# A change to a kernel

A Trainium2 kernel in Tile for eight cores. Each change is traced through the code before it is run; then its result is given, and at the end why.

## The inputs

From the reference program:

~~~python
D_MODEL = 1024
BATCH = 1
SEQ = 512
DEPTH = 2
HG_HEADS = 4
HG_DIM = 64
HG_WIDTH = HG_HEADS * HG_DIM
HG_CHUNK = 64
ATT_HEADS = 4
ATT_DIM = 64
ATT_WIDTH = ATT_HEADS * ATT_DIM
IDX_HEADS = 8
IDX_DIM = 64
TOPK_MAX = 256
Q_BLOCK = 128
ROPE_THETA = 10000.0
SSM_HEADS = 8
SSM_HEADDIM = 64
SSM_WIDTH = SSM_HEADS * SSM_HEADDIM
SSM_GROUPS = 2
SSM_STATE = 128
SSM_CONV = 4
SSM_CHUNK = 128
CONV_CH = SSM_WIDTH + 2 * SSM_GROUPS * SSM_STATE
MIX_WIDTH = HG_WIDTH + ATT_WIDTH + SSM_WIDTH
IN_SPLITS = (HG_WIDTH, HG_WIDTH, HG_WIDTH, HG_WIDTH,
             ATT_WIDTH, ATT_DIM, ATT_DIM, IDX_HEADS * IDX_DIM, IDX_DIM, IDX_HEADS,
             SSM_WIDTH, CONV_CH, SSM_HEADS)
IN_WIDTH = (4 * HG_WIDTH + ATT_WIDTH + 2 * ATT_DIM + IDX_HEADS * IDX_DIM + IDX_DIM + IDX_HEADS
            + SSM_WIDTH + CONV_CH + SSM_HEADS)
D_FF = 2816
EPS = 1e-6
NEG_BIG = -1e30
kernel_name = "hybrid_hgrn2_dsa_ssd_macaron_adaln"
~~~

The reference program's inputs, by name, type and shape, before any split over the cores:

~~~text
x: bfloat16 [1, 512, 1024]
c: bfloat16 [1, 1024]
w_ada: bfloat16 [2, 1024, 9216]
b_ada: bfloat16 [2, 9216]
norm_g: bfloat16 [2, 3, 1024]
w_ffn_gu: bfloat16 [2, 2, 1024, 5632]
w_ffn_down: bfloat16 [2, 2, 2816, 1024]
w_in: bfloat16 [2, 1024, 3536]
w_out: bfloat16 [2, 1024, 1024]
lb_logits: bfloat16 [2, 256]
hg_norm_g: bfloat16 [2, 256]
idx_k_norm_g: bfloat16 [2, 64]
idx_k_norm_b: bfloat16 [2, 64]
conv_w: bfloat16 [2, 4, 1024]
conv_b: bfloat16 [2, 1024]
dt_bias: bfloat16 [2, 8]
a_log: bfloat16 [2, 8]
d_skip: bfloat16 [2, 8]
ssm_norm_g: bfloat16 [2, 512]
final_norm_g: bfloat16 [1024]
~~~

## The kernel

This version passes the check below. Parts that the changes do not touch are left out, as marked.

~~~python
import numpy as np
import ml_dtypes
import concourse.bass as bass
from concourse import mybir
BF = mybir.dt.bfloat16
F32 = mybir.dt.float32
U16 = mybir.dt.uint16
AF = mybir.ActivationFunctionType
OP = mybir.AluOpType
AX = mybir.AxisListType
ET = mybir.EngineType
D = 1024
NT = 512
R = 8
TO = 64
DFF = 2816
FL = 352
MT = ((0, 128), (128, 128), (256, 96))
EPS = 1e-6
NEG = -1e30
NIT = 8
STOP = 9
LEVELS = (64, 32, 16, 8, 4, 2, 1)
GRP = [list(range(8))]
def input_shard_spec():
    m = ("core_a", "core_b", "hbm")
    return {
        "x": (None, m, None),
        "c": (None, m),
        "w_ada": (None, m, None),
        "w_ffn_down": (None, None, m, None),
    }
def _consts():
# ... lines 34 to 36 left out
    def add(name, a):
        nonlocal off
        full = np.zeros((128, a.shape[1]), np.float32)
        full[: a.shape[0]] = a
        cols[name] = (off, a.shape[1])
        parts.append(full)
        off += a.shape[1]
    i128 = np.eye(128, dtype=np.float32)
    add("ident", i128)
    add("o1024", np.full((128, 128), 1.0 / 1024, np.float32))
    rot = np.zeros((128, 128), np.float32)
# ... lines 48 to 63 left out
    t = np.arange(128)[None, :]
    add("tones", np.concatenate([(s <= t).astype(np.float32), np.ones((128, 384), np.float32)], 1))
    add("dneg", np.where(s <= t, 0.0, NEG).astype(np.float32))
    dup = np.zeros((64, 128), np.float32)
# ... lines 68 to 70 left out
    add("i2", np.tile(np.eye(64, dtype=np.float32), (2, 2)))
# ... lines 72 to 95 left out
    rope = np.stack([np.tile(np.cos(ang), (4, 1)), np.tile(np.sin(ang), (4, 1))], 1).astype(np.float32)
# ... lines 97 to 100 left out
def kernel(tc, ins, outs):
    nc = tc.nc
    V, S, P, T, Q = nc.vector, nc.scalar, nc.gpsimd, nc.tensor, nc.sync
# ... lines 104 to 114 left out
    with es, nc.allow_non_contiguous_dma("small loads"), nc.allow_low_precision("bf16 activations"):
        K = es.enter_context(tc.sbuf_pool(name="keep", bufs=1))
        W = es.enter_context(tc.sbuf_pool(name="wts", bufs=1))
        B2 = es.enter_context(tc.sbuf_pool(name="work2", bufs=2))
        B1 = es.enter_context(tc.sbuf_pool(name="work1", bufs=1))
        PS = es.enter_context(tc.psum_pool(name="ps", bufs=4))
        PSS = es.enter_context(tc.psum_pool(name="pss", bufs=1))
        PSN = es.enter_context(tc.psum_pool(name="psn", bufs=1))
        PS2 = es.enter_context(tc.psum_pool(name="ps2", bufs=1))
        def psum(shape=None, dt=F32):
            t = PS.tile([128, 512], F32, name="pst", tag="pst")
            return t
        gate = {"on": None}
        def ldma(out, in_):
            i = nc.sync.dma_start(out=out, in_=in_)
            if gate["on"] is not None:
                tc.add_manual_dep(
                    i.ins,
                    gate["on"].ins.name,
                    mybir.DependencyInfo(mybir.DependencyClass.Sync, mybir.DependencyReason.DATA),
                    reason="keeps the queue free for the exchanges",
                )
            return i
        xr = B1.tile([64, D], BF, name="xr", tag="t3")
        ldma(out=xr[:], in_=ins["x"][0, :, :])
        nfirst = 256
        cb = K.tile([128, cols["gt"][0] + 128], BF, name="cblob")
        ldma(out=cb[:, 0:nfirst], in_=d_blob[:, 0:nfirst])
        crow = K.tile([128, 1], BF, name="crow")
        ldma(out=crow[:], in_=ins["c"][0, :].unsqueeze(1))
        def load_ada(l, j):
            wa = B2.tile([128, 3072], BF, name="wada")
            ldma(out=wa[:], in_=ins["w_ada"][l, :, j * 3072 : (j + 1) * 3072])
            return wa
        wa0 = [load_ada(0, 0)]
        def C(name):
            if name == "triu":
                return C("tones")[:, 0:128]
            if name == "ones":
                return C("tones")[:, 128:256]
            o, n = cols[name]
            return cb[:, o : o + n]
        ident = C("ident")
        def load_gu(l, i):
            gu = B2.tile([128, 8, 2 * FL], BF, name="gu")
            src = ins["w_ffn_gu"][l, i].rearrange("(kt p) n -> p kt n", p=128)
            ldma(out=gu[:, :, 0:FL], in_=src[:, :, bass.ds(pid * FL, FL)])
            ldma(out=gu[:, :, FL : 2 * FL], in_=src[:, :, bass.ds(pid * FL + DFF, FL)])
            return gu
        def load_dn(l, i):
            dn = B2.tile([128, 3, D], BF, name="dn")
            sd = ins["w_ffn_down"][l, i]
            ldma(out=dn[:, 0:2, :], in_=sd[0:256, :].rearrange("(m p) n -> p m n", p=128))
            ldma(out=dn[0:96, 2, :], in_=sd[256:352, :])
            return dn
        def load_ffn(l, i):
            gu = load_gu(l, i)
            return gu, load_dn(l, i)
        def load_mix(l):
            w = ins["w_in"][l].rearrange("(kt p) n -> p kt n", p=128)
            wF = W.tile([128, 8, 640], BF, name="wF")
            wT = W.tile([128, 8, 98], BF, name="wT")
            wO = W.tile([128, 8, 1032], BF, name="wO")
            def ld(dst, o, n):
                ldma(out=dst, in_=w[:, :, bass.ds(o, n)])
# ... lines 180 to 192 left out
        def load_mix2(l):
            ld, wF, wO = mixrest[l]
            ld(wF[:, :, 256:320], pid * 64 + 2504, 64)
            ld(wF[:, :, 320:384], pid * 64 + 1992, 64)
            ld(wF[:, :, 384:512], gr * 128 + 3016, 128)
            ld(wF[:, :, 512:640], gr * 128 + 3272, 128)
            ld(wO[:, :, 776:1032], 768, 256)
        def load_out(l):
            woh = W.tile([96, 8, D], BF, name="woh")
            woa = W.tile([128, 2, D], BF, name="woa")
            wo = ins["w_out"][l]
            ldma(out=woh[64:96, :, :], in_=wo[0:256, :].rearrange("(r p) n -> p r n", p=32))
            ldma(out=woh[0:64, :, :], in_=wo[512:1024, :].rearrange("(r p) n -> p r n", p=64))
            ldma(out=woa[:], in_=wo[256:512, :].rearrange("(a p) n -> p a n", p=128))
            return woh, woa
        ffw = {}
        gu00 = load_gu(0, 0)
        st1 = K.tile([128, 128], BF, name="st1")
        ldma(out=st1[0:48, :], in_=ins["norm_g"].rearrange("l i (t p) -> (l i t) p", p=128))
        ldma(out=st1[48:56, :], in_=ins["final_norm_g"].rearrange("(t p) -> t p", p=128))
        stb = K.tile([72, 2, 128], BF, name="stb")
        ldma(out=stb[:], in_=ins["b_ada"].rearrange("l (t p) -> t l p", p=128))
        onesf = K.tile([128, 1], F32, name="onesf")
        V.memset(onesf[:], 1.0)
        ini = K.tile([128, 2], F32, name="ini")
        bisc = K.tile([128, NIT, 3], F32, name="bisc")
        for hf in range(2):
            rows = slice(64 * hf, 64 * hf + 64)
            for e in range(2):
                kv = 2 * e + hf + 1
                V.memset(ini[rows, e : e + 1], kv / 5.0)
                for it in range(NIT):
                    w0 = 0.2 ** (it + 1)
                    if e == 0:
                        P.memset(bisc[rows, it, 0:1], w0)
                    P.memset(bisc[rows, it, e + 1 : e + 2], kv * (w0 if it == NIT - 1 else w0 - w0 / 5))
        dgs = [K.tile([128, 4, 128], BF, name=f"dg{j}") for j in range(3)]
        dskd = K.tile([64, 64], BF, name="dskd")
        identf = K.tile([64, 64], F32, name="identf")
        V.tensor_copy(identf[:], ident[0:64, 0:64])
        epsc = K.tile([128, 1], F32, name="epsc")
        V.memset(epsc[:], EPS)
        def bc(ap, n):
            return ap.unsqueeze(2).to_broadcast([ap.shape[0], ap.shape[1], n])
        phase = {"set": None, "pre": None, "users": []}
        def dep(frm, to):
            tc.add_manual_dep(
                frm.ins, to.ins.name, mybir.DependencyInfo(mybir.DependencyClass.NoSync, mybir.DependencyReason.DATA), reason="act table"
            )
        def table(name):
            old = phase["users"]
            pre = S.preload_act_table_set(name)
            for u in old:
                dep(pre, u)
            phase.update(set=name, pre=pre, users=[])
        SETS = {
            AF.Exp: "natural_log_exp_and_others",
            AF.Ln: "natural_log_exp_and_others",
            AF.Silu: "silu_and_others",
        }
        def act(out, in_, func, **kw):
            need = SETS.get(func)
            if need is not None:
                assert phase["set"] == need, (func, phase["set"])
            i = S.activation(out, in_, func, **kw)
            if need is not None:
                dep(i, phase["pre"])
                phase["users"].append(i)
            return i
        EXPSET = "natural_log_exp_and_others"
        SILUSET = "silu_and_others"
        def rsqrt(ps, parts, n, tag):
            t = B1.tile([128, n], F32, name=tag)
            act(t[parts, :], ps, AF.Ln, bias=epsc[parts, :])
            act(t[parts, :], t[parts, :], AF.Exp, scale=-0.5)
            return t
        xT = K.tile([128, 8, TO], F32, name="xT")
        lastpe = [None]
        def keep_warm(n):
            p = PS2.tile([128, 1024], F32, name="ps2")
            for k in range(n):
                dep(T.matmul(p[:, 0:512], ident, C("tones"), start=True, stop=True), lastpe[0])
        def rstd_of_x():
            sq = B1.tile([128, 8, TO], BF, name="sq")
            for hf in range(2):
                act(sq[:, 4 * hf : 4 * hf + 4, :], xT[:, 4 * hf : 4 * hf + 4, :], AF.Square)
            ps = psum()
            for d in range(8):
                lastpe[0] = T.matmul(ps[:, 0:TO], C("o1024"), sq[:, d, :], start=d == 0, stop=d == 7)
            return rsqrt(ps[:, 0:TO], slice(0, 128), TO, "rsx")
        def allgather(mine, name, shape, dt):
            every = B1.tile([128, 8] + shape, dt, name=name)
            pat = "R p " + " ".join("abc"[: len(shape)])
            pat = pat + " -> S p R " + " ".join("abc"[: len(shape)])
            with tc.collective(replica_groups=GRP, shared_outs=[every[:]], sems=1) as cc:
                (rv,) = cc.sems
                n = cc.remote_dma_broadcast_einops(every[:], mine, remote_sem=rv, repeat=pat)
                cc.wait_inc(rv, n, acquire=[every[:]])
            return every
        class Pair:
            def __init__(self, shape, dt, names, repeat=None, rearrange=None, tiles=None):
                self.dst = tiles or [B1.tile(shape, dt, name=nm) for nm in names]
                self.kw = dict(repeat=repeat) if repeat else dict(rearrange=rearrange)
            def __enter__(self):
                self.blk = tc.collective(replica_groups=GRP, shared_outs=[t[:] for t in self.dst], sems=2)
                self.cc = self.blk.__enter__()
                self.sems = list(self.cc.sems)
                self.n = []
                return self
            def send(self, k, src):
                self.n.append(self.cc.remote_dma_broadcast_einops(self.dst[k][:], src, remote_sem=self.sems[k], **self.kw))
            def wait(self, k):
                self.cc.wait_inc(self.sems[k], self.n[k], acquire=[self.dst[k][:]])
            def __exit__(self, *a):
                if a[0] is None:
                    self.wait(0)
                    self.wait(1)
                return self.blk.__exit__(*a)
        AGP = "R p a b -> S p R a b"
        def alltoall(src, name, parts, f, dt):
            dst = B1.tile([parts, 8, f], dt, name=name)
            with tc.collective(replica_groups=GRP, shared_outs=[dst[:]], sems=1) as cc:
                (rv,) = cc.sems
                n = cc.remote_dma_broadcast_einops(dst[:], src[:], remote_sem=rv, rearrange="R p S f -> S p R f")
                cc.wait_inc(rv, n, acquire=[dst[:]])
            return dst
        class Behind:
            def __init__(self, eng, cur, key):
                self.eng, self.cur, self.key = eng, cur, key
            def __getattr__(self, name):
                f = getattr(self.eng, name)
                def g(*a, **k):
                    r_ = f(*a, **k)
                    if self.key in self.cur:
                        dep(r_, self.cur[self.key])
                    return r_
                return g
        table(EXPSET)
        sc_ = K.tile([128, 1], BF, name="silc")
        ce = K.tile([128, 2], F32, name="ce")
        act(ce[:, 0:1], crow[:], AF.Exp, scale=-1.0)
        V.tensor_scalar_add(ce[:, 1:2], ce[:, 0:1], 1.0)
        V.reciprocal(ce[:, 0:1], ce[:, 1:2])
        V.tensor_mul(sc_[:], ce[:, 0:1], crow[:])
        mod = K.tile([128, 2, 72], F32, name="mod")
        def ada_mv(l, wa, tag):
            n = 24 * len(wa)
            ps = psum()
            for j in range(n):
                T.matmul(ps[:, j : j + 1], wa[j // 24][:, (j % 24) * 128 : (j % 24 + 1) * 128], sc_[:], start=True, stop=True)
            pm = B1.tile([128, n], F32, name="pm" + tag)
            V.tensor_copy(pm[:], ps[:, 0:n])
            return allgather(pm[:], "evm" + tag, [n], F32)
        def ada_fin(l, ev, j0, n):
            red = V.tensor_reduce(mod[:, l, j0 : j0 + n], ev[:].rearrange("p r j -> p j r"), AX.X, OP.add)
            V.tensor_add(mod[:, l, j0 : j0 + n], mod[:, l, j0 : j0 + n], bada[:, l, j0 : j0 + n])
            return red
        evm0 = ada_mv(0, wa0[0:1], "a")
        ps = PS.tile([128, 1024], BF, name="pstb", tag="pst")
        for d in range(8):
            T.transpose(ps[:, d * TO : d * TO + TO], xr[:, d * 128 : (d + 1) * 128], ident[0:64, 0:64])
        V.tensor_copy(xT[:].rearrange("p d t -> p (d t)"), ps[:, 0:512])
        r0 = rstd_of_x()
        hx = B2.tile([128, 8, TO], BF, name="hown")
        with Pair([128, 8, 4, TO], BF, ("every0", "every1"), repeat=AGP) as pr_:
            for hf in range(2):
                ds_ = slice(4 * hf, 4 * hf + 4)
                V.tensor_mul(hx[:, ds_, :], xT[:, ds_, :], r0[:].unsqueeze(1).to_broadcast([128, 4, TO]))
                pr_.send(hf, hx[:, ds_, :])
        ev0 = pr_.dst
        ps = PS.tile([128, 1024], BF, name="pstb", tag="pst")
        T.transpose(ps[:, 0:56], st1[0:56, :], ident[0:56, 0:56])
        ng = K.tile([128, 56], F32, name="ng")
        V.tensor_copy(ng[:], ps[:, 0:56])
        bada = K.tile([128, 2, 72], F32, name="bada")
        for l in range(2):
            ps = PS.tile([128, 1024], BF, name="pstb", tag="pst")
            T.transpose(ps[:, 0:72], stb[:, l, :], ident[0:72, 0:72])
            V.tensor_copy(bada[:, l, :], ps[:, 0:72])
        Am = K.tile([128, 2, 3, 8], F32, name="Am")
        Gm = K.tile([128, 2, 3, 8], F32, name="Gm")
        def modprep(l, i):
            scl = mod[:, l, 24 * i + 8 : 24 * i + 16]
            V.scalar_tensor_tensor(Am[:, l, i, :], scl, 1.0, ng[:, (l * 3 + i) * 8 : (l * 3 + i) * 8 + 8], OP.add, OP.mult)
            V.tensor_scalar_mul(Gm[:, l, i, :], mod[:, l, 24 * i + 16 : 24 * i + 24], 1.0 if i == 1 else 0.5)
        gate["on"] = ada_fin(0, evm0, 0, 24)
        modprep(0, 0)
        st2 = K.tile([32, 2, 128], BF, name="st2")
        V.memset(st2[:], 0.0)
        hs = K.tile([1, 2, 3], BF, name="hs")
        lbrow = K.tile([1, 2, 64], BF, name="lbrow")
        smalls = [
            (lbrow[:], ins["lb_logits"][:, bass.ds(hd * 64, 64)].unsqueeze(0)),
            (st2[0:8, :, 0:64], ins["ssm_norm_g"].rearrange("l (r p) -> r l p", p=64)),
            (st2[0:8, :, 64:96], ins["hg_norm_g"].rearrange("l (r p) -> r l p", p=32)),
            (st2[25:26, :, 64:128], ins["idx_k_norm_g"][:, :].unsqueeze(0)),
            (st2[26:27, :, 64:128], ins["idx_k_norm_b"][:, :].unsqueeze(0)),
        ]
        for j, (o, n) in enumerate(((pid * 64, 64), (gr * 128 + 512, 128), (gr * 128 + 768, 128))):
            smalls.append((st2[8 + 5 * j : 12 + 5 * j, :, 0:n], ins["conv_w"].rearrange("l k c -> k l c")[:, :, bass.ds(o, n)]))
            smalls.append((st2[12 + 5 * j : 13 + 5 * j, :, 0:n], ins["conv_b"][:, :].unsqueeze(0)[:, :, bass.ds(o, n)]))
        for j, nm in enumerate(("dt_bias", "a_log", "d_skip")):
            smalls.append((hs[:, :, j : j + 1], ins[nm][:, bass.ds(pid, 1)].unsqueeze(0)))
        def some(n):
            for _ in range(min(n, len(smalls))):
                o_, i_ = smalls.pop(0)
                ldma(out=o_, in_=i_)
        ffw[0, 0] = (gu00, load_dn(0, 0))
        some(3)
        wa0.append(load_ada(0, 1))
        some(4)
        wa0.append(load_ada(0, 2))
        some(3)
        ldma(out=cb[:, nfirst:], in_=d_blob[:, nfirst:])
        some(2)
        ropo = K.tile([128, 2, TO], F32, name="ropo")
# ... lines 409 to 411 left out
        rope = K.tile([128, 2, NT], F32, name="rope")
        ldma(out=rope[:], in_=d_rope[:, :, :])
        some(9)
        mk = K.tile([128, 5, 128], U16, name="mk")
        clt = K.tile([128, 8, 128], BF, name="clt")
        cneg = K.tile([64, NT], BF, name="cneg")
        def load_consts():
            ldma(out=cneg[:], in_=d_cneg[bass.ds(pid * TO, TO), :])
            ldma(out=clt[:], in_=d_cl[:, :, :])
            ldma(out=mk[:], in_=d_masks[:, :, :])
        prm = K.tile([128, 2, 32], F32, name="prm")
        hsb = K.tile([128, 2, 3], F32, name="hsb")
        lbr = K.tile([128, 2, 256], F32, name="lbr")
        lbt = K.tile([128, 64], F32, name="lbt")
        def params(si):
            for l in range(2):
                ps = PS.tile([128, 1024], BF, name="pstb", tag="pst")
                dep(T.transpose(ps[:, 0:32], st2[:, l, :], ident[0:32, 0:32]), si)
                V.tensor_copy(prm[:, l, :], ps[:, 0:32])
                ps = psum()
                T.matmul(ps[:, 0:3], C("ones")[0:1, :], hs[:, l, :], start=True, stop=True)
                V.tensor_copy(hsb[:, l, :], ps[:, 0:3])
                act(hsb[:, l, 1:2], hsb[:, l, 1:2], AF.Exp)
                V.tensor_scalar_mul(hsb[:, l, 1:2], hsb[:, l, 1:2], -1.0)
            ps = psum()
            T.matmul(ps[:, 0:128], C("ones")[0:1, :], lbrow[:].rearrange("p a b -> p (a b)"), start=True, stop=True)
            V.tensor_copy(lbt[:], ps[:, 64:128])
            V.tensor_sub(lbt[:], ps[:, 0:64], lbt[:])
# ... lines 440 to 446 left out
        def norm_h(l, i):
            xa = B1.tile([128, 8, TO], F32, name="xa", tag="t1")
            xb = B1.tile([128, 8, TO], F32, name="xb", tag="t2")
            h = B2.tile([128, 8, TO], BF, name="hown")
# ... lines 451 to 453 left out
            r = rstd_of_x()
            keep_warm(4 if i == 1 else 10)
            with Pair([128, 8, 4, TO], BF, ("every0", "every1"), repeat=AGP) as pr_:
                for hf, q_ in enumerate(hs_):
# ... lines 458 to 464 left out
        def ffn(l, i, ev, mid=None, wait=None):
            gu, dn = ffw[l, i]
            table(SILUSET)
            actv = B1.tile([128, 3, NT], BF, name="act", tag="actv")
            p2 = PS2.tile([128, 1024], F32, name="ps2")
            pp = [[psum()[:], psum()[:]], [psum()[:], psum()[:]], [p2[:, 0:512], p2[:, 512:1024]]]
            for kt in range(8):
                for m, (mo, mw) in enumerate(MT):
                    for g in range(2):
                        T.matmul(
                            pp[m][g][0:mw, :].rearrange("p (r j) -> p r j", r=8),
                            gu[:, kt, g * FL + mo : g * FL + mo + mw],
                            ev[kt // 4][:, :, kt % 4, :],
                            start=kt == 0,
                            stop=kt == 7,
                        )
            for m, (mo, mw) in enumerate(MT):
                sg = B2.tile([128, NT], BF, name="sg")
                si = act(sg[0:mw, :], pp[m][0][0:mw, :], AF.Silu)
                V.tensor_mul(actv[0:mw, m, :], sg[0:mw, :], pp[m][1][0:mw, :])
            table(EXPSET)
            if mid is not None:
                mid(si)
            snd = B1.tile([128, 2, 8, 4, TO], BF, name="snd", tag="big")
            with Pair([128, 8, 256], BF, ("rc0", "rc1"), rearrange="R p S f -> S p R f") as pr_:
                for d in range(8):
                    pd = psum()
                    for m, (mo, mw) in enumerate(MT):
                        T.matmul(pd[:], dn[0:mw, m, d * 128 : (d + 1) * 128], actv[0:mw, m, :], start=m == 0, stop=m == 2)
                    src = pd[:].rearrange("p (s j) -> p s j", s=8)
                    gs = Gm[:, l, 2 * i, d : d + 1]
                    if d % 2 == 0:
                        V.tensor_scalar_mul(snd[:, d // 4, :, d % 4, :], src, gs)
                    else:
                        act(snd[:, d // 4, :, d % 4, :], src, AF.Identity, scale=gs)
                    if d % 4 == 3:
                        hf = d // 4
                        pr_.send(hf, snd[:, hf].rearrange("p s d j -> p s (d j)"))
            rcs = pr_.dst
            if wait is not None:
                wait()
            pt = psum()
            for hf in range(2):
                for r in range(8):
                    T.matmul(pt[:, 256 * hf : 256 * hf + 256], ident, rcs[hf][:, r, :], start=r == 0, stop=r == 7)
                q_ = slice(4 * hf, 4 * hf + 4)
                V.tensor_add(xT[:, q_, :], xT[:, q_, :], pt[:, 256 * hf : 256 * hf + 256].rearrange("p (d j) -> p d j", d=4))
        def prep(l):
            pr = prm[:, l, :]
            for j, np_ in enumerate((64, 128, 128)):
                for k in range(4):
                    P.tensor_scalar_mul(dgs[j][0:np_, k, 0:np_], ident[0:np_, 0:np_], pr[0:np_, 8 + 5 * j + k : 9 + 5 * j + k])
            P.tensor_scalar_mul(dskd[:], ident[0:64, 0:64], hsb[0:64, l, 2:3])
        def mixer(l, h, ev, early_loads, late_loads):
            wF, wT, wO = mixw[l]
            pr = prm[:, l, :]
            pqi = psum()
            for j in range(6):
                for kt in range(8):
                    T.matmul(pqi[:, j * 64 : j * 64 + 64], wO[:, kt, j * 128 : j * 128 + 128], h[:, kt, :], start=kt == 0, stop=kt == 7)
            pw = psum()
            wiv = wO[:, :, 768:776].rearrange("p k (m b r) -> p k b r m", b=2, r=2)
            for b in range(2):
                for kt in range(8):
                    T.matmul(
                        pw[64 * b : 64 * b + 64, 0:4].rearrange("p (r m) -> p r m", r=2),
                        h[:, kt, :],
                        wiv[:, kt, b, :, :],
                        start=kt == 0,
                        stop=kt == 7,
                    )
            wm = B1.tile([128, 8], F32, name="wm")
            dep(V.tensor_reduce(wm[:], wF[:, :, 192:256], AX.X, OP.add), hlast[0])
            V.tensor_scalar_mul(wm[:], wm[:], 1.0 / 64)
            wFc = B1.tile([128, 8, 128], BF, name="wFc")
            P.tensor_copy(wFc[:, :, 0:64], wF[:, :, 128:192])
            V.tensor_sub(wFc[:, :, 64:128], wF[:, :, 192:256], bc(wm[:], 64))
            qr = B1.tile([128, 6, TO], BF, name="qr")
            V.tensor_copy(qr[:].rearrange("p j t -> p (j t)"), pqi[:, 0:384])
            prq = psum()
            T.matmul(prq[:, 0:384], C("rot"), qr[:].rearrange("p j t -> p (j t)"), start=True, stop=True)
            qf = B1.tile([128, 6, TO], BF, name="qf")
            qt1 = B1.tile([128, 6, TO], F32, name="qt1", tag="t1")
            qt2 = B1.tile([128, 6, TO], F32, name="qt2", tag="t2")
            cs_ = ropo[:, 0, :].unsqueeze(1).to_broadcast([128, 6, TO])
# ... lines 550 to 553 left out
            wq = B1.tile([128, 4], F32, name="wq")
            V.tensor_copy(wq[:], pw[:, 0:4])
            dw = B1.tile([128, 4, 128], BF, name="dw")
            for a in range(4):
                P.tensor_scalar_mul(dw[:, a, :], C("i2"), wq[:, a : a + 1])
            gm = B1.tile([96, 8, TO], BF, name="gm")
            P.tensor_copy(gm[0:64, :, :], bc(pr[0:64, 0:8], TO))
            def projF(o, lo=0, hi=8, p=None, w=wF):
                if p is None:
                    p = psum()
                for kt in range(lo, hi):
                    T.matmul(
                        p[:].rearrange("p (r j) -> p r j", r=8), w[:, kt, o : o + 128], ev[kt // 4][:, :, kt % 4, :], start=kt == 0, stop=kt == 7
                    )
                return p
            xpad = B1.tile([64, NT + 4], BF, name="xpad")
            bpad = B1.tile([128, NT + 4], BF, name="bpad")
            cpad = B1.tile([128, NT + 4], BF, name="cpad")
            for t in (xpad, bpad, cpad):
                P.memset(t[:, 0:3], 0.0)
            zr = B1.tile([64, NT], BF, name="zr")
            with tc.high_priority(offset=400):
                pk = projF(0, w=wFc)
                isq = B1.tile([128, NT], BF, name="isq", tag="isq")
                act(isq[64:128, :], pk[64:128, :], AF.Square)
                kr = B1.tile([128, NT], BF, name="kr")
# ... lines 580 to 587 left out
            with tc.high_priority(offset=400):
                pvr = psum()
                T.matmul(pvr[64:128, :], C("o64")[64:128, :], isq[64:128, :], start=True, stop=True)
                irs = rsqrt(pvr[64:128, :], slice(64, 128), NT, "irt")
                iy = B1.tile([128, NT], F32, name="iy", tag="t3")
# ... lines 593 to 595 left out
            ff = B1.tile([64, NT], F32, name="ff")
            qh = B1.tile([128, 256], BF, name="qh")
# ... lines 598 to 603 left out
            with tc.high_priority(offset=400):
                prk = psum()
                T.matmul(prk[:], C("rot"), kr[:], start=True, stop=True)
                kt1 = B1.tile([128, NT], F32, name="kt1", tag="t1")
                kt2 = B1.tile([128, NT], F32, name="kt2", tag="t2")
                kf = B1.tile([128, NT], BF, name="kf")
# ... lines 610 to 612 left out
            with tc.high_priority(offset=400):
                pkw = psum()
                T.matmul(pkw[:], C("swp"), kf[:], start=True, stop=True)
                kf2 = B1.tile([128, NT], BF, name="kf2")
                S.copy(kf2[:], pkw[:])
            big = B1.tile([128, 4096], BF, name="mixbig", tag="big")
            rl = big[:, 0:2048].rearrange("p (a t) -> p a t", a=4)
            pscr = PSS.tile([128, 512], F32, name="pscr", tag="pscr")
            with tc.high_priority(offset=400):
                for r in (1, 0):
                    rows = slice(64 * r, 64 * r + 64)
                    src = kf if r == 1 else kf2
                    for m in range(2):
                        a = 2 * r + m
                        p = psum()
                        for b in range(2):
                            T.matmul(p[64 * b : 64 * b + 64, :], qf[rows, 2 + 2 * m + b, :], src[rows, :], start=True, stop=True)
                        if m == 0:
                            lastr = act(rl[:, a, :], p[:], AF.Relu)
                        else:
                            V.tensor_relu(rl[:, a, :], p[:])
                for n, a in enumerate((2, 3, 0, 1)):
                    T.matmul(pscr[:], dw[:, a, :], rl[:, a, :], start=n == 0, stop=n == 3, skip_group_check=True)
                lohi = B1.tile([128, 2], F32, name="lohi")
                V.tensor_reduce(lohi[:, 0:1], pscr[:], AX.X, OP.min)
                V.tensor_reduce(lohi[:, 1:2], pscr[:], AX.X, OP.max)
                T.matmul(pscr[:], C("dup")[0:64, :], cneg[:], start=False, stop=True, skip_group_check=True)
                ssb = B1.tile([128, NT], F32, name="ssb", tag="t3")
                S.copy(ssb[:], pscr[:])
                rng = B1.tile([128, 1], F32, name="rng")
                V.tensor_sub(rng[:], lohi[:, 1:2], lohi[:, 0:1])
                stp = B1.tile([128, NIT, 3], F32, name="stp")
                V.tensor_scalar_mul(stp[:], bisc[:], rng[:])
                t0 = B1.tile([128, 2], F32, name="t00")
                V.tensor_scalar(t0[:], ini[:], rng[:], lohi[:, 0:1], OP.mult, OP.add)
            thr = B1.tile([128, 1], F32, name="thr")
            msend = B1.tile([96, 8, TO], BF, name="msend")
            pna = PSN.tile([128, 512], F32, name="pna", tag="pn")
            pnb = PSS.tile([128, 512], F32, name="pnb", tag="pscr")
            t0b = B1.tile([128, 2], F32, name="t0b")
            P.tensor_sub(t0b[:], t0[:], stp[:, 0, 1:3])
            cur = {}
            def crit():
                ta, tb = t0[:, 0:1], t0[:, 1:2]
                bs = t0b
                for it in range(NIT):
                    jk = B2.tile([128, NT], BF, name="jk")
                    jk2 = B1.tile([128, NT], BF, name="jk2")
                    cna = B2.tile([128, 1], F32, name="cna")
                    cnb = B2.tile([128, 1], F32, name="cnb")
                    cur["s"] = act(jk[:], ssb[:], AF.Sign, bias=ta, scale=-1.0, accum_out=cna[:])
                    cur["v"] = V.tensor_scalar(jk2[:], ssb[:], tb, None, OP.is_ge, OP.add, accum_out=cnb[:])
                    ia = B2.tile([128, 1], BF, name="ia")
                    P.tensor_scalar(ia[:], cna[:], 256.5, None, OP.is_le)
                    ib = B2.tile([128, 1], BF, name="ib")
                    P.tensor_scalar(ib[:], cnb[:], 127.5, None, OP.is_ge)
                    for p_ in (pna, pnb):
                        T.matmul(p_[:, it : it + 1], C("i2"), ia[:], start=True, stop=False)
                        cur["t"] = T.matmul(p_[:, it : it + 1], C("i2"), ib[:], start=False, stop=True)
                    if it == NIT - 1:
                        V.scalar_tensor_tensor(thr[:], pnb[:, it : it + 1], stp[:, it, 0:1], bs[:, 0:1], OP.mult, OP.add)
                    else:
                        t2a = B2.tile([128, 1], F32, name="t2a")
                        t2b = B2.tile([128, 1], F32, name="t2b")
# ... lines 677 to 679 left out
                        bs = B2.tile([128, 2], F32, name="bs")
# ... lines 681 to 683 left out
                ngm = B1.tile([128, NT], BF, name="ngm")
                pa = [
                    PSS.tile([128, 512], F32, name="pa0", tag="pscr"),
                    PSN.tile([128, 512], F32, name="pa1", tag="pn"),
                ]
                for r in range(2):
                    src = kf if r == 0 else kf2
                    for b in range(2):
                        T.matmul(
                            pa[r][64 * b : 64 * b + 64, :],
                            qf[64 * r : 64 * r + 64, b, :],
                            src[64 * r : 64 * r + 64, :],
                            start=True,
                            stop=False,
                            skip_group_check=True,
                        )
                V.tensor_scalar(ngm[:], ssb[:], thr[:], NEG, OP.is_lt, OP.mult)
                mx = B1.tile([128, 2], F32, name="mx")
                rs = B1.tile([128, 2], F32, name="rs")
                ri = B1.tile([128, 2], F32, name="ri")
                pe = big[:, 2048:3072].rearrange("p (a t) -> p a t", a=2)
                dri = B1.tile([128, 2, 128], BF, name="dri")
                for a in range(2):
                    T.matmul(pa[a][:], ident, ngm[:], start=False, stop=True, skip_group_check=True)
                    V.tensor_reduce(mx[:, a : a + 1], pa[a][:], AX.X, OP.max)
                    V.tensor_scalar_mul(mx[:, a : a + 1], mx[:, a : a + 1], -0.125)
# ... lines 710 to 712 left out
                for a in range(2):
                    V.reciprocal(ri[:, a : a + 1], rs[:, a : a + 1])
                    V.tensor_scalar_mul(dri[:, a, :], ident, ri[:, a : a + 1])
                    pt = psum()
                    for j in range(4):
                        T.matmul(pt[:, j * 128 : j * 128 + 128], pe[:, a, j * 128 : j * 128 + 128], dri[:, a, :], start=True, stop=True)
                    if a == 0:
                        S.copy(pT[:, a, :, :].rearrange("p j t -> p (j t)"), pt[:])
                    else:
                        V.tensor_copy(pT[:, a, :, :].rearrange("p j t -> p (j t)"), pt[:])
                    yield
                pav = psum()
# ... lines 725 to 736 left out
            mixa = B1.tile([128, 2, TO], BF, name="mixa")
            hv = B1.tile([128, 4, 32], BF, name="hv")
            av = B1.tile([128, 4, 64], BF, name="av")
            dtr = B1.tile([128, 4], F32, name="dtr")
            sz = B1.tile([64, NT], BF, name="sz")
            fx = []
            def actx(*a, **k):
                r_ = act(*a, **k)
                if "s" in cur:
                    dep(r_, cur["s"])
                return r_
            VX, SX, TX = Behind(V, cur, "v"), Behind(S, cur, "s"), Behind(T, cur, "t")
# ... lines 749 to 764 left out
            def early():
# ... lines 766 to 771 left out
                sgt = B1.tile([96, 8, TO], BF, name="sgt")
# ... lines 773 to 787 left out
                table(SILUSET)
                dep(phase["pre"], lastr)
                actx(sz[:], zr[:], AF.Silu)
                actx(sgt[64:96, :, :], sgt[64:96, :, :], AF.Silu)
                for j, np_ in enumerate((64, 128, 128)):
                    f = B1.tile([np_, NT], BF, name=f"fx{j}")
# ... lines 794 to 798 left out
            dts = B1.tile([128, 4], F32, name="dts")
            ms = B1.tile([128, 1280], BF, name="ms")
            mo = (0, 512, 896, 1152, 1280)
            def ssm_a():
                t1 = B1.tile([128, 4], F32, name="t1s")
                t2 = B1.tile([128, 4], F32, name="t2s")
# ... lines 805 to 808 left out
                dta = B1.tile([128, 4], F32, name="dta")
                VX.tensor_scalar_mul(dta[:], dts[:], hsb[:, l, 1:2])
                dh = B1.tile([128, 2, 4], BF, name="dh")
# ... lines 812 to 816 left out
                for j in range(4):
                    for a in range(2):
                        TX.matmul(
                            pcs[:, 128 * j : NT],
                            dh[:, a, j : j + 1].to_broadcast([128, 128]),
                            C("tones")[:, 0 : NT - 128 * j],
                            start=j == 0 and a == 0,
                            stop=j == 3 and a == 1,
                            skip_group_check=True,
                        )
                for a in range(2):
                    TX.matmul(pcc[:, 0:4], C("triu"), dh[:, a, :], start=a == 0, stop=False, skip_group_check=True)
                for a in range(2):
                    for j in range(3):
                        TX.matmul(
# ... lines 832 to 835 left out
                            stop=a == 1 and j == 2,
                            skip_group_check=True,
                        )
                yield
                ncs = B1.tile([128, 4], F32, name="ncs")
                VX.tensor_scalar_mul(ncs[:], pcc[:, 0:4], -1.0)
                dgm = B1.tile([128, 4, 128], F32, name="dgm", tag="t1")
# ... lines 843 to 852 left out
            def ssm_b():
                xs, bm, cm = fx
                pxt = PS.tile([128, 1024], BF, name="pstb", tag="pst")
                for j in range(4):
                    TX.transpose(pxt[:, j * 64 : j * 64 + 64], xs[:, j * 128 : j * 128 + 128], ident[0:64, 0:64])
                xdt = B1.tile([128, 4, 64], BF, name="xdt")
                VX.tensor_mul(xdt[:], pxt[:, 0:256].rearrange("p (j d) -> p j d", j=4), bc(dts[:], 64))
                for j in range(4):
                    p = psum()
                    TX.matmul(p[:, 128 * j : NT], bm[:, 128 * j : 128 * j + 128], cm[:, 128 * j : NT], start=True, stop=True)
                    mj = ms[:, mo[j] : mo[j + 1]]
                    VX.tensor_mul(mj, p[:, 128 * j : NT], mj)
                    if j != 2:
                        yield
                py = psum()
                TX.matmul(py[0:64, :], dskd[:], xs[:], start=True, stop=False, skip_group_check=True)
                for j in range(4):
                    TX.matmul(py[0:64, 128 * j : NT], xdt[:, j, :], ms[:, mo[j] : mo[j + 1]], start=False, stop=j == 3, skip_group_check=True)
                VX.tensor_mul(msend[0:64, :, :].rearrange("p s j -> p (s j)"), py[0:64, :], sz[:])
                yield
            def hgrn():
# ... lines 874 to 877 left out
                u = B1.tile([128, 256], F32, name="hu")
# ... lines 879 to 881 left out
                ls = B1.tile([128, 256], F32, name="hls")
                VX.scalar_tensor_tensor(ls[:], fl, 0.0, u[:], OP.min, OP.subtract)
                kl = B1.tile([128, 256], F32, name="hkl")
                VX.tensor_sub(kl[:], ls[:], fl)
                yield
                kT = B1.tile([128, 4, 64], BF, name="hkT")
                kT2 = kT[:].rearrange("p b k -> p (b k)")
                lh = B1.tile([128, 2, 256], BF, name="hlh")
                if l == 0:
# ... lines 891 to 893 left out
                    VX.scalar_tensor_tensor(lh[:, 1, :], ls[:], fmin, lh[:, 0, :], OP.max, OP.subtract)
                else:
                    lf = u
                    actx(kl[:], kl[:], AF.Exp)
# ... lines 898 to 907 left out
                pkt = PS.tile([128, 1024], BF, name="pstb", tag="pst")
                for b in range(4):
                    r0_ = 64 * (b // 2)
                    TX.transpose(pkt[r0_ : r0_ + 64, (b % 2) * 128 : (b % 2) * 128 + 128], kT[:, b, :], ident)
                yield
                kh = B1.tile([128, 256], BF, name="hkh")
                VX.tensor_copy(kh[:], pkt[:, 0:256])
                yield
                ee = B1.tile([128, 2, 8, 128], BF, name="hee", tag="rc0")
                qq = B1.tile([128, 2, 8, 128], BF, name="hqq", tag="rc1")
                kk = B1.tile([128, 2, 7, 128], BF, name="hkk", tag="actv")
                for c in range(2):
                    pD = PS2.tile([128, 1024], F32, name="ps2")
# ... lines 921 to 936 left out
                s4 = B1.tile([128, 4, 128], BF, name="s4")
# ... lines 938 to 953 left out
                ebe = B1.tile([128, 256], BF, name="ebe")
                actx(ebe[:], pbe[:, 0:256], AF.Exp)
                eto = B1.tile([128, 2], F32, name="eto")
                actx(eto[:], pbe[:, 257:259], AF.Exp)
                ke = B1.tile([128, 4, 64], BF, name="ke")
# ... lines 959 to 961 left out
                for h2 in range(2):
                    for b in range(3):
                        TX.matmul(pst3[64 * h2 : 64 * h2 + 64, b * 32 : b * 32 + 32], ke[:, b, :], hv[:, b, :], start=True, stop=True)
                yield
                sst = B1.tile([128, 3, 32], F32, name="sst")
                VX.tensor_copy(sst[:].rearrange("p a b -> p (a b)"), pst3[:, 0:96])
                Hb = B1.tile([128, 3, 32], BF, name="Hb")
                H2 = B1.tile([128, 32], F32, name="H2")
# ... lines 970 to 973 left out
                pdg = B1.tile([128, 256], BF, name="pdg")
                VX.tensor_mul(pdg[:], kh[:], qh[:])
                for c in range(2):
                    TX.matmul(pst3[:, 128 + 2 * c : 130 + 2 * c], pdg[:, c * 128 : c * 128 + 128], C("hsel"), start=True, stop=True)
                hvd = B1.tile([128, 4, 32], BF, name="hvd")
                VX.tensor_mul(
# ... lines 980 to 984 left out
                for n2 in range(3):
                    p = PS2.tile([128, 1024], F32, name="ps2")
                    nm = 2 if n2 < 2 else 1
                    for a in range(2):
                        rows = slice(64 * a, 64 * a + 64)
                        for m in range(nm):
                            n = 2 * n2 + m
                            for c in range(2):
                                o0 = a * 512 + m * 256 + c * 128
                                if n == 0:
                                    TX.matmul(p[:, o0 : o0 + 128], kk[rows, c, 2, :], qq[rows, c, 2, :], start=True, stop=True)
                                    for lv, (M, offs) in enumerate(((64, (0,)), (32, (0, 64)))):
                                        for o in offs:
                                            TX.matmul(
                                                p[o : o + M, o0 + o + M : o0 + o + 2 * M],
                                                kk[rows, c, lv, o : o + M],
                                                qq[rows, c, lv, o + M : o + 2 * M],
                                                start=True,
                                                stop=True,
                                                tile_position=(64 * a, o),
                                            )
                                else:
                                    TX.matmul(p[:, o0 : o0 + 128], kk[rows, c, n + 2, :], qq[rows, c, n + 2, :], start=True, stop=True)
                    pv4 = p[:].rearrange("p (a m x) -> p a m x", a=2, m=2)
                    for m in range(nm):
# ... lines 1010 to 1017 left out
                for i in range(4):
                    a, c = i // 2, i % 2
                    mm = [(hv[:, i, :], s4[:, i, :]), (hvd[:, i, :], ident)]
                    if i > 0:
                        mm.append((Hb[64 * a : 64 * a + 64, i - 1, :], qq[64 * a : 64 * a + 64, c, 7, :]))
# ... lines 1023 to 1029 left out
            def step(w):
                g_ = live.get(w)
                if g_ is None:
                    return False
                with tc.high_priority(offset={"c": 600, "h": 300}.get(w, 0)):
                    try:
                        next(g_)
                        return True
                    except StopIteration:
                        live[w] = None
                        return False
# ... lines 1041 to 1058 left out
            msq = B1.tile([96, 8, TO], BF, name="msq", tag="isq")
            act(msq[:], mrc[:], AF.Square)
            mg = B1.tile([96, 8, TO], BF, name="mg")
# ... lines 1062 to 1068 left out
            for hh in range(4):
                for k in range(2):
                    lastpe[0] = T.matmul(pst_[64:96, hh * 64 : hh * 64 + 64], sl[0:96, 64:96], msq[:, 2 * hh + k, :], start=k == 0, stop=k == 1)
            keep_warm(5)
            mr = rsqrt(pst_[0:96, 0:256], slice(0, 96), 256, "mrt")[0:96, :].rearrange("p (h t) -> p h t", h=4)
            m2 = B1.tile([96, 4, 2, TO], BF, name="m2")
# ... lines 1075 to 1077 left out
            pos = [
                PSN.tile([128, 512], F32, name="pout0", tag="pn"),
                PSS.tile([128, 512], F32, name="pout1", tag="pscr"),
            ]
            rt = B1.tile([128, 8, TO], F32, name="rtmp", tag="t3")
            for hf in range(2):
# ... lines 1084 to 1100 left out
                V.tensor_add(xT[:, q_, :], xT[:, q_, :], rt[:, q_, :])
        for l in range(2 if STOP > 3 else 1):
            if l == 0:
                ev = ev0
                for d in range(8):
                    evd = ev[d // 4][:, :, d % 4, :]
                    if d % 3 == 2:
                        act(evd, evd, AF.Identity, scale=Am[:, 0, 0, d : d + 1], bias=mod[:, 0, d : d + 1])
                    else:
                        V.tensor_scalar(evd, evd, Am[:, 0, 0, d : d + 1], mod[:, 0, d : d + 1], OP.mult, OP.add)
            else:
                _, ev = norm_h(l, 0)
            evs = {}
            def wait0():
                evs["b"] = ada_mv(0, wa0[1:3], "")
            def mid0(si):
                params(si)
                prep(0)
            ffn(l, 0, ev, mid0 if l == 0 else None, wait0 if l == 0 else None)
            if l == 0:
                ada_fin(0, evs["b"], 24, 48)
                modprep(0, 1)
                modprep(0, 2)
            else:
                prep(1)
            if STOP == 1:
# ... lines 1127 to 1129 left out
            def early_loads():
                ffw[l, 1] = load_ffn(l, 1)
                if l == 0:
                    wa1.append(load_ada(1, 0))
                    wa1.append(load_ada(1, 1))
            def late_loads():
                if l == 0:
                    ev1 = ada_mv(1, wa1, "")
                    ada_fin(1, ev1, 0, 48)
                    modprep(1, 0)
                    modprep(1, 1)
                    mixw[1] = load_mix(1)
                    load_mix2(1)
                    ffw[1, 0] = load_ffn(1, 0)
                    wa1.append(load_ada(1, 2))
            def wait1():
                evs["c"] = ada_mv(1, wa1[2:3], "a")
# ... lines 1147 to 1149 left out
            _, ev = norm_h(l, 2)
            ffn(l, 1, ev, None, wait1 if l == 0 else None)
            if l == 0:
                ada_fin(1, evs["c"], 48, 24)
                modprep(1, 2)
        xf = B1.tile([128, 8, TO], F32, name="xa", tag="t1")
        xo = B2.tile([128, 8, TO], BF, name="hown")
        for hf in range(2):
# ... lines 1158 to 1161 left out
        evf = [B1.tile([64, 8, 512], BF, name="evf0", tag="big"), B2.tile([64, 8, 512], BF, name="evf1", tag="gu")]
        with Pair(None, None, None, repeat="R p a -> S p R a", tiles=evf) as pr_:
            for hf in range(2):
                q_ = slice(4 * hf, 4 * hf + 4)
                V.tensor_mul(xo[:, q_, :], xf[:, q_, :], r[:].unsqueeze(1).to_broadcast([128, 4, TO]))
                pf_ = PS.tile([128, 1024], BF, name="pstb", tag="pst")
                for d in range(4):
                    T.transpose(pf_[0:64, d * 128 : d * 128 + 128], xo[:, 4 * hf + d, :], ident)
                fin = B1.tile([64, 512], BF, name=f"fin{hf}", tag=f"rc{hf}")
                if hf == 0:
                    S.copy(fin[:], pf_[0:64, 0:512])
                else:
                    V.tensor_copy(fin[:], pf_[0:64, 0:512])
                pr_.send(hf, fin[:])
        for hf in range(2):
            (Q if hf == 0 else S).dma_start(out=ov[hf], in_=evf[hf][:])
~~~

## The check

Each version is built for the chip and then run in the instruction-level simulator with its race detector on. The run must end, and the outputs must be finite and agree with the reference within bounds. A version can fail by a data race, a semaphore race, a deadlock, NaN or inf, wrong values, a read of memory that it has not written, or a refusal by the build. The simulator fills memory that was never written with NaN and refuses most reads of bytes that still belong to an earlier tile. Tile gives a tile its slot at its first write; tiles of one tag take their slots in the order in which the code first writes them, while other ready work may be reordered; a deadlock over slots is found when the kernel is built.

## Change 1, to the kernel above

~~~diff
--- before.py
+++ after.py
@@ -268,10 +268,10 @@
             return t
         xT = K.tile([128, 8, TO], F32, name="xT")
         lastpe = [None]
-        def keep_warm(n):
+        def keep_warm(n, src=None):
             p = PS2.tile([128, 1024], F32, name="ps2")
             for k in range(n):
-                dep(T.matmul(p[:, 0:512], ident, C("tones"), start=True, stop=True), lastpe[0])
+                dep(T.matmul(p[:, 0:512], ident, C("tones") if src is None else src, start=True, stop=True), lastpe[0])
         def rstd_of_x():
             sq = B1.tile([128, 8, TO], BF, name="sq")
             for hf in range(2):
@@ -353,6 +353,7 @@
             T.transpose(ps[:, d * TO : d * TO + TO], xr[:, d * 128 : (d + 1) * 128], ident[0:64, 0:64])
         V.tensor_copy(xT[:].rearrange("p d t -> p (d t)"), ps[:, 0:512])
         r0 = rstd_of_x()
+        keep_warm(9, wa0[0][:, 0:512])
         hx = B2.tile([128, 8, TO], BF, name="hown")
         with Pair([128, 8, 4, TO], BF, ("every0", "every1"), repeat=AGP) as pr_:
             for hf in range(2):
@@ -506,7 +507,9 @@
             pt = psum()
             for hf in range(2):
                 for r in range(8):
-                    T.matmul(pt[:, 256 * hf : 256 * hf + 256], ident, rcs[hf][:, r, :], start=r == 0, stop=r == 7)
+                    lastpe[0] = T.matmul(pt[:, 256 * hf : 256 * hf + 256], ident, rcs[hf][:, r, :], start=r == 0, stop=r == 7)
+                if hf == 0:
+                    keep_warm(3)
                 q_ = slice(4 * hf, 4 * hf + 4)
                 V.tensor_add(xT[:, q_, :], xT[:, q_, :], pt[:, 256 * hf : 256 * hf + 256].rearrange("p (d j) -> p d j", d=4))
         def prep(l):
~~~

### Trace

1. The hunks, in order.
   - `keep_warm` gains `src=None`. The moving operand is `C("tones")` or `src`; the output is still `p[:, 0:512]` of a "ps2" tile.
   - After `r0 = rstd_of_x()`, `keep_warm(9, wa0[0][:, 0:512])` is added. It touches the "ps2" tag, the first "wada" tile and `ident`.
   - In `ffn`, the receive matmuls now set `lastpe[0]`, and `keep_warm(3)` runs at `hf == 0`. It touches "ps2" and `C("tones")`.

2. Old callers of `keep_warm`: `keep_warm(4 if i == 1 else 10)` and `keep_warm(5)` pass no `src`, so they still stream `C("tones")`. Nothing alters for them.

3. Is every byte of the first new call written before it is read? `add("ident", ...)` takes columns 0-127 and `o1024` 128-255, so `ident` lies in `cb[:, 0:256]`, loaded by `ldma(out=cb[:, 0:nfirst], ...)` with nfirst = 256. `tones` lies beyond 256, and that load comes later, at `ldma(out=cb[:, nfirst:], ...)`. The call avoids it by passing `wa0[0][:, 0:512]`. That tile is [128, 3072], filled whole by `ldma(out=wa[:], in_=ins["w_ada"][l, :, 0:3072])` when `wa0` is made. All 128 partitions and 512 columns are therefore written.

4. Are the operands legal? The stationary operand is `ident`, 128 x 128 bf16; the moving one is 128 x 512 bf16 with unit step. The output is 128 x 512 fp32 = 2048 bytes. The Trainium skill's PSUM page limits one matmul output to a 2 KiB bank, 512 fp32, which this fills exactly.

5. Is `lastpe[0]` still None at that point? `rstd_of_x` assigns it for d = 0..7, and `r0 = rstd_of_x()` is the line before. Each of the 9 matmuls gets a NoSync edge to the d = 7 matmul, an earlier instruction on the same engine. The edge points backwards only.

6. "wada" has bufs=2. `load_ada(0, 0)` takes slot 0, `load_ada(0, 1)` slot 1, and `load_ada(0, 2)` slot 0 again. Could the third load overwrite columns 0-511 while the warm matmuls read them? They are recorded readers of `wa0[0]`, so the tile's release covers them along with `ada_mv(0, wa0[0:1], "a")`. No later line reads `wa0[0]`; `wait0` uses `wa0[1:3]`. For a cycle, the warm matmuls would have to need the third load. They need `xr`, `cb[:, 0:256]`, `wa0[0]` and the square, and, by the order of the "pst" tag, come after `ada_mv`'s matmuls with `sc_`; none of these is behind `gate["on"]`.

7. "ps2" has bufs=1 and holds 1024 fp32, two banks. Its order of first writes begins: warm(9), `p2` of ffn(0, 0), warm(3), norm_h's warm tile. Warm(9) has no reader and ends with its ninth matmul. `p2` then takes the slot and receives `pp[2]` for kt = 0..7, with g = 0 in columns 0-511 and g = 1 in 512-1023. These are written at kt = 0 with start=True, so leftovers from the warm matmuls cannot be added.

8. Does warm(3) claim the slot while `p2` still has readers? The readers are the `Silu` and `V.tensor_mul` at m = 2, both coded before the down projection. That projection reads `actv`, and the exchange and `pt` come after it. `p2` can be freed without warm(3), so nothing circular arises. Where another ffn or norm_h follows, the next "ps2" tile waits for three matmuls that need only `rcs[0]`, already acquired at `Pair.__exit__`.

9. Can warm(3) break the sum in `pt`? At hf = 0, r runs 0..7 into columns 0-255, with stop at r = 7; the warm matmuls follow in another bank. At hf = 1, r = 0 starts columns 256-511. Its `first_mm` clears the bits of the whole bank, but group 0 is closed and the data stay, as the PSUM page says. VectorE reads columns 0-255 in that same bank while hf = 1 writes wait: within one tile, accesses by two engines to one bank are serialized. The warm matmuls merely fill that gap.

10. Is `tones` loaded for warm(3)? `ldma(out=cb[:, nfirst:], ...)` is written before the layer loop, hence before every ffn. Its gate, `ada_fin(0, evm0, 0, 24)`, rests on an exchange that precedes any ffn, so the matmul's wait can be met.

11. Later users of `lastpe[0]`: it is left on the hf = 1, r = 7 matmul. `rstd_of_x` and the mixer's `pst_` loop reassign it ahead of their warm calls. Parts of `norm_h` are left out, though its printed `keep_warm` follows `rstd_of_x()`.

12. Neither call sits inside a collective block: one precedes the first `Pair`, the other follows its exit. No semaphore of the kernel's own and no SBUF tile is added, and PSUM remains 4 + 1 + 1 + 2 = 8 banks.

13. Weighing: no fault was found, and no result depends on the new products. The riskiest new access is the read of `wa0[0][:, 0:512]` against slot reuse by `load_ada(0, 2)`; the tile's release, which covers the tracked read, closes it. The forecast is that the version passes.

Verdict before the run: it passes the check (chance of passing: 94 in 100).

### Result

The version passed the check.

## Why change 1 passed

A near version read memory that it had not written, or went out of bounds:

~~~text
concourse.bass_interp.WorkerFailure: Worker process crashed during simulation: 1 (exit code 1), 2 (exit code 1), 3 (exit code 1), 4 (exit code 1), 5 (exit code 1), 6 (exit code 1), 7 (exit code 1), 8 (exit code 1)
Worker 1 raised RuntimeError: Attempt to read data for sbuf tensor cblob_122 (id: 7) accessed memory that's uninitialized
(The other workers' errors are in this exception's `raised`, and on stderr.)
~~~

From that version to this one:

~~~diff
--- before.py
+++ after.py
@@ -269,8 +269,8 @@
         xT = K.tile([128, 8, TO], F32, name="xT")
         lastpe = [None]
-        def keep_warm(n):
+        def keep_warm(n, src=None):
             p = PS2.tile([128, 1024], F32, name="ps2")
             for k in range(n):
-                dep(T.matmul(p[:, 0:512], ident, C("tones"), start=True, stop=True), lastpe[0])
+                dep(T.matmul(p[:, 0:512], ident, C("tones") if src is None else src, start=True, stop=True), lastpe[0])
         def rstd_of_x():
             sq = B1.tile([128, 8, TO], BF, name="sq")
@@ -354,5 +354,5 @@
         V.tensor_copy(xT[:].rearrange("p d t -> p (d t)"), ps[:, 0:512])
         r0 = rstd_of_x()
-        keep_warm(9)
+        keep_warm(9, wa0[0][:, 0:512])
         hx = B2.tile([128, 8, TO], BF, name="hown")
         with Pair([128, 8, 4, TO], BF, ("every0", "every1"), repeat=AGP) as pr_:
~~~

The easiest place to break is the moving operand of the nine matmuls added after `r0 = rstd_of_x()`. At that point only `ldma(out=cb[:, 0:nfirst], in_=d_blob[:, 0:nfirst])` has been written, with `nfirst = 256`. `ident` fills columns 0-127 and `o1024` 128-255, so `tones`, added later, starts at or past column 256. Its bytes come from `ldma(out=cb[:, nfirst:], in_=d_blob[:, nfirst:])`, which the code places after this call and behind `gate["on"]`. A read coded ahead of its only writer gets no dependency on that write.

The near version's plain `keep_warm(9)` streamed `C("tones")`, and its run stopped with uninitialized data in `cblob_122`. The message does not name the instruction, but the only use that the differing lines alter is the moving operand of those nine matmuls, and with it altered the run passes, so they are the reader.

This version passes `wa0[0][:, 0:512]`. `load_ada(0, 0)` writes all 3072 columns on 128 partitions before the call, and the stationary `ident` lies in the loaded part. The products of the added warm matmuls are never read, so no value changes. The rule is the code's order of write and read, with the check's refusal of unwritten memory.

The other calls still use `tones`, but they are coded after the full load, which precedes the layer loop.

On a chip. No chip run of this version is shown, and a pass in the simulator leaves that open.

The trace in hindsight. The forecast was right. Step 3 decided it: it placed `tones` past column 256 and found `wa0[0]` written, which is the near version's fault exactly. Step 8 is false in "need only `rcs[0]`": the three matmuls read `ident` and `C("tones")`, and follow by `dep` the r = 7 matmul, which is what reads `rcs[0]`; step 10 supplies the `tones` load. Step 4's 2048 bytes are per partition, not for the whole 128 x 512 output. Step 13 ranked the "wada" slot reuse as the riskiest point of this version; the near run failed elsewhere, on the unloaded `tones` that step 3 had closed. The pass settles, as far as the build and the simulator go, the doubts about the "ps2" slot order and the reuse of `wa0[0]`. Step 11 leaned on the partly left-out `norm_h`, and said so.

To carry over. When a filler instruction is moved or added early in a kernel, check each operand's byte range against the loads coded before it, especially a constant blob loaded in two parts, even if the result is discarded.
